# A change to a kernel

A Trainium2 kernel in raw Bass. Each change is traced through the code before it is run; then its result is given, and at the end why.

## The inputs

From the reference program:

~~~python
D_MODEL = 1024
BATCH = 1
SEQ = 128
DEPTH = 2
DEC_BATCH = 1
DEC_SEQ = 512
PAST_LEN = 256
GRID_W = 64
D_MIX = D_MODEL
N_DIFF_HEADS = 4
DIFF_HEAD_DIM = 64
DIFF_V_DIM = 2 * DIFF_HEAD_DIM
D_DIFF_QK = N_DIFF_HEADS * 2 * DIFF_HEAD_DIM
D_DIFF = N_DIFF_HEADS * DIFF_V_DIM
N_MLA_HEADS = 4
MLA_NOPE_DIM = 64
MLA_ROPE_DIM = 32
MLA_V_DIM = 128
Q_LORA = 256
KV_LORA = 128
D_MLA = N_MLA_HEADS * MLA_V_DIM
D_IN_PROJ = 2 * D_DIFF_QK + D_DIFF + Q_LORA + KV_LORA + MLA_ROPE_DIM
D_FF = 2816
N_EXPERTS = 8
TOP_K = 2
D_FF_EXPERT = 1408
N_DENSE = (DEPTH + 1) // 2
N_MOE = DEPTH // 2
ROPE_THETA = 10000.0
RMS_EPS = 1e-6
Q_BLOCK = 128
kernel_name = "hymba_diffmla_diffusion_step"
~~~

The reference program's inputs, by name, type and shape:

~~~text
x_prompt: float32 [1, 128, 1024]
x_sample: float32 [1, 512, 1024]
cache_diff_k: float32 [1, 2, 256, 4, 128]
cache_diff_v: float32 [1, 2, 256, 4, 128]
cache_mla_ckv: float32 [1, 2, 256, 128]
cache_mla_krope: float32 [1, 2, 256, 32]
c: float32 [1, 1024]
c_ctx: float32 [1024]
w_ada: float32 [2, 1024, 6144]
b_ada: float32 [2, 6144]
norm_mix_g: float32 [2, 1024]
norm_ffn_g: float32 [2, 1024]
w_in: float32 [2, 1024, 1952]
mla_q_norm_g: float32 [2, 256]
mla_kv_norm_g: float32 [2, 128]
w_uq: float32 [2, 256, 384]
w_uk: float32 [2, 128, 256]
w_uv: float32 [2, 128, 512]
diff_lq1: float32 [2, 64]
diff_lk1: float32 [2, 64]
diff_lq2: float32 [2, 64]
diff_lk2: float32 [2, 64]
diff_subln_g: float32 [2, 128]
w_o: float32 [2, 1024, 1024]
w_gate: float32 [1, 1024, 2816]
w_up: float32 [1, 1024, 2816]
w_down: float32 [1, 2816, 1024]
router: float32 [1, 1024, 8]
moe_w_gate: float32 [1, 8, 1024, 1408]
moe_w_up: float32 [1, 8, 1024, 1408]
moe_w_down: float32 [1, 8, 1408, 1024]
final_norm_g: float32 [1024]
~~~

## The kernel

This version passes the check below. Parts that the changes do not touch are left out, as marked.

~~~python
import math
from contextlib import ExitStack
import numpy as np
import concourse.bass as bass
from concourse import mybir
P = 128
D_MODEL, KC = 1024, 8
N_LAT, N_PROMPT = 512, 128
T = N_LAT + N_PROMPT
TX = T + 2
TT = T // P
PAST = 256
NKEY = PAST + T
KT = NKEY // P
LAT_KEYS = PAST + N_LAT
DEPTH = 2
HEADS, HD = 4, 64
QL, KVL, ROPE, NOPE = 256, 128, 32, 64
MQK = NOPE + ROPE
D_FF, FC = 2816, 22
NE, D_FFE, FCE = 8, 1408, 11
# ... lines 22 to 24 left out
D_SCALE, M_SCALE = HD ** -0.5, MQK ** -0.5
ITEMS = HEADS * TT
V_BADA, V_MIX, V_FFN, V_FIN, V_QN, V_KVN, V_SUB = 0, 96, 112, 128, 136, 140, 142
NV = 144
RING, RING_F = 3, 2048
SUBS_KEPT, SUB_F = 2, 1024
TH = T // 2
# ... lines 32 to 34 left out
CHUNKS = [(0, 448), (448, 896), (896, 1408)]
BLK = [(0, 3), (3, 7), (7, 11)]
DCH = 512
# ... lines 38 to 83 left out
    + [("ffn", k) for k in range(8)]
def sq_at(l, kind, k):
# ... lines 86 to 91 stand in the diff
    def m(label, sem, val):
        main[label] = len(main_freed)
        main_freed.append((sem, val))
    def x(label, sem, val):
        aux[label] = len(aux_freed)
        aux_freed.append((sem, val))
# ... lines 98 to 101 left out
    for l in range(DEPTH):
# ... lines 103 to 116 left out
        for r in range(8):
            x(("rot", l, r), "rot_used", 9 * l + r + 1)
# ... lines 119 to 133 stand in the diff
        for d in range(KC):
            m(("o", l, d), "x_upd", (24 if l else 0) + d + 1)
# ... lines 136 to 155 left out
MAIN, AUX, MAIN_FREED, AUX_FREED = plan()
# ... lines 157 to 159 left out
    def add(label, piece, ks, cs, group, sem="main_done"):
        labels.append(label)
        value = {"main_done": MAIN, "aux_done": AUX}[sem][group] + 1 if sem != "down_first" else group
# ... lines 163 to 194 left out
    for label in SUB_AT:
# ... lines 196 to 202 left out
SUB_SLOT, SUB_LAST = sub_slots()
def piece_freed(n):
# ... lines 205 to 212 stand in the diff
    return (1, M_TURN[i]) if i in M_TURN else None
def turns_before(i):
    return sum(turn_at(j) is not None for j in range(i))
N_TURN = 2 * TT
def build(nc, d):
# ... lines 218 to 231 left out
    with ctx:
# ... lines 233 to 235 left out
        def sem(name):
            sems[name] = ctx.enter_context(nc.semaphore(name))
            return sems[name]
# ... lines 239 to 248 left out
        cos_d, sin_d = sb("cos_d", [P, N_LAT]), sb("sin_d", [P, N_LAT])
        cos_m, sin_m = sb("cos_m", [P, N_LAT]), sb("sin_m", [P, N_LAT])
        swap_d, swap_m = sb("swap_d", [P, P]), sb("swap_m", [P, P])
        ident, ones, before = sb("ident", [P, P]), sb("ones", [P, P]), sb("before", [P, P])
# ... lines 253 to 261 left out
        stat = sb("stat", [P, ITEMS, 7])
# ... lines 263 to 274 left out
        AR = ATT + 2 * 512 + RING * RING_F + SMALL_W + KC * TX + 2 * SUBS_KEPT * SUB_F
        HT = KC * TX
# ... lines 277 to 279 left out
        arena = zone[:, HT:HT + AR]
# ... lines 281 to 285 left out
        k_t = cut(4 * NKEY, "p (h n) -> p h n", h=4)
        q_t = cut(4 * T, "p (h n) -> p h n", h=4)
        v_n = cut(4 * NKEY, "p (t n) -> p t n", t=KT)
# ... lines 289 to 291 left out
        e_buf = cut(4 * LAT_KEYS, "p (s m n) -> p s m n", s=2, m=2)
        pt_buf = cut(2 * LAT_KEYS, "p (s k n) -> p s k n", s=2, k=6)
        rtmp = cut(1024, "p (s n) -> p s n", s=2)
# ... lines 295 to 298 left out
        wkr = cut(KC * ROPE, "p (k n) -> p k n", k=KC)
        kr_raw = cut(T)
        h_split_at, sub_at = at[0], at[0] + KC * TX
        ada_row0 = arena[:, 15360:17408].rearrange("p (u n) -> p u n", u=4)
        e_at = 4 * NKEY + 4 * T + 4 * NKEY + NKEY + 2 * T + NKEY
# ... lines 304 to 309 stand in the diff
        f32r = mybir.dt.float32r
        d_tok = arena[:, h_split_at + 4 * TX:h_split_at + 4 * TX + 4 * T].rearrange("p (t h n) -> p t h n", t=TT, h=4)
        m_tok = rtmp.rearrange("p s (h n) -> p s h n", h=4)
# ... lines 313 to 368 left out
        ps = ctx.enter_context(nc.psum_tensor("ps", [P, 8 * 512], f32))
        def pair(n):
            return ps[:, 1024 * n:1024 * n + T]
        def main_pair(label):
            return pair(MAIN[label] % 3)
        AUXP = pair(3)
        def halves(ap):
            return ap.rearrange("p (c n) -> p c n", c=2)[:, :, 0:TH]
        def main_halves(label):
            n = MAIN[label] % 3
            return halves(ps[:, 1024 * n:1024 * n + 1024])
# ... lines 380 to 384 left out
        layer_w_in, cache_k_in, cache_v_in, cache_c_in = ([sem(f"{n}{l}") for l in range(DEPTH)] for n in
                                                          ("layer_w_in", "cache_k_in", "cache_v_in", "cache_c_in"))
        kr_copied, kr_summed, kr_rotated, kr_done, uq_out = (sem(n) for n in ("kr_copied", "kr_summed", "kr_rotated", "kr_done", "uq_out"))
        main_done, aux_done = sem("main_done"), sem("aux_done")
# ... lines 389 to 392 left out
        late_turned = sem("late_turned")
# ... lines 394 to 402 stand in the diff
        mid_bank = sem("mid_bank")
# ... lines 404 to 423 left out
        y_out, kv_out = sem("y_out"), sem("kv_out")
# ... lines 425 to 444 left out
        def sub_raw(q):
# ... lines 446 to 449 left out
            src = ring[:, n % RING, 0:kk * w].rearrange("p (k n) -> p k n", k=kk)
            return src[:, k0:k1, c0:c1], (w_in_ring[n % RING], 16 * (n // RING + 1))
        def sub_of(part, q):
            _, (k0, k1), (c0, c1), _ = SUBS[q]
            n, slot = (k1 - k0) * (c1 - c0), SUB_SLOT[q]
            shared, own = ((sub_hi, own_hi), (sub_lo, own_lo))[part]
# ... lines 456 to 463 stand in the diff
            return turned_at(f) + 768
        def item(i):
            qt, h = divmod(i, HEADS)
# ... lines 467 to 480 left out
        def _(sp):
# ... lines 482 to 487 left out
            def piece(n):
# ... lines 489 to 496 left out
                if kind[0] == "in":
                    src, c, w, kk = w_in[kind[1]], kind[2], kind[3], KC
                elif kind[0] == "o":
                    src, c, w, kk = w_o[kind[1]], kind[2] * 256, 256, KC
                elif kind[0] in ("gate", "up"):
                    src, c, w, kk = (w_gate if kind[0] == "gate" else w_up)[0], kind[1] * 256, 256, KC
                else:
                    js = FF_HALF[kind[1]]
                    src, c, w, kk = w_down[0, :, js[0]:js[-1] + 1, :], kind[2] * P, P, len(js)
# ... lines 506 to 526 left out
            def expert_piece(e, n):
# ... lines 528 to 530 left out
                else:
                    src = (m_up if u == "up" else m_gate)[:, bass.ds(e * KC + k0, k1 - k0), CHUNKS[c][0]:CHUNKS[c][1]]
# ... lines 533 to 566 left out
        def _(pool):
            steps_done = [0]
            def link(ins):
                steps_done[0] += 1
                ins.then_inc(pool_step, 1)
                pool.wait_ge(pool_step, steps_done[0])
# ... lines 573 to 575 left out
            def rope_item(l, r):
                n = 9 * l + r
                src = raw[:, n % 2, :]
# ... lines 579 to 584 left out
            for l in range(DEPTH):
# ... lines 586 to 594 left out
                pool.wait_ge(cache_c_in[l], 16 * N_CACHE_C)
                pool.wait_ge(kv_out, 16 * 4 * (l + 1))
# ... lines 597 to 602 stand in the diff
            pool.wait_ge(late_rows_done, PAIRS_BEFORE[1] + len(ADA_PAIRS[1]))
# ... lines 604 to 631 left out
        def _(act):
# ... lines 633 to 646 left out
            def sub_hi_part(q):
                raw_w, arrival = sub_raw(q)
                act.wait_ge(*arrival)
                if SUB_LAST[q] is not None:
                    wait_named(act, SUBS[SUB_LAST[q]][3])
                nc.scalar.activation(sub_of(HI, q), raw_w, ACT.Copy).then_inc(t_hi, 1)
            def modulate(n, l, which, split=True, ks=range(KC)):
                for k in ks:
                    act.wait_ge(xn_ready, 8 * n + k + 1)
                    s0 = 0 if which == 0 else 24
                    for c, (a, b) in enumerate(((0, N_LAT), (N_LAT, T))):
                        ins = nc.scalar.activation(h_t[:, k, a:b], h_t[:, k, a:b], ACT.Identity,
                                                   bias=mod[:, l, s0 + k, c:c + 1],
                                                   scale=gain[:, l, which, k, c:c + 1])
                    ins.then_inc(h_ready, 1)
                    if split:
                        act.wait_ge(h_ready, 8 * n + k + 1)
                        nc.scalar.activation(h_hi[:, k, 0:T], h_t[:, k, :], ACT.Copy).then_inc(h_hi_ready, 1)
            def raw_item(l, r):
                n = 9 * l + r
                act.wait_ge(main_done, MAIN[("rope", l, r)] + 1)
# ... lines 668 to 678 stand in the diff
                    for k in range(KC):
# ... lines 680 to 682 left out
                    sub_hi_part(q)
# ... lines 684 to 714 left out
                for g in range(0 if l else 3):
                    src = main_halves(("lora", l, g))
# ... lines 717 to 726 left out
                nc.scalar.activation(halves(kr_raw), main_halves(("kr", l)), ACT.Copy).then_inc(kr_copied, 1)
# ... lines 728 to 730 left out
                raw_item(l, 1)
                sub_hi_part(q + 6)
                root(4 * l + 3)
                for r in range(2, 8):
# ... lines 735 to 741 stand in the diff
                act.dma_start(d["new_k"][l], k_t[:, :, NKEY - N_PROMPT:NKEY]).then_inc(kv_out, 16)
                act.wait_ge(kr_done, l + 1)
# ... lines 744 to 759 stand in the diff
                            act.wait_ge(lat_normed, 2 * l + 2)
# ... lines 761 to 767 stand in the diff
                    def values_out(i):
                        it = base + i
                        qt, h, _ = item(i)
                        act.wait_ge(pv_done, it + 1)
                        src = ps[:, values_at(f):values_at(f) + P]
                        if f == 0:
                            nc.scalar.activation(d_tok[:, qt, h, :], src, ACT.Copy).then_inc(pv_evac, 1)
                            return
                        if i == 0:
                            act.wait_ge(rope_done, 9 * l + 9)
                        if h == 0 and qt >= 2:
                            act.wait_ge(o_turned, N_TURN * l + TT + qt - 1)
                        act.wait_ge(inv_ready, ITEMS * l + i + 1)
                        nc.scalar.activation(m_tok[:, qt % 2, h, :], src, ACT.Copy, scale=stat[:, i, 4:5]).then_inc(pv_evac, 1)
                    def squares(i):
                        qt, h, _ = item(i)
                        act.wait_ge(pv_evac, base + i + 1)
                        nc.scalar.activation(sq[:, i % 2, 0:P], d_tok[:, qt, h, :], ACT.Square,
                                             accum_out=stat[:, i, 6:7]).then_inc(head_sq, 1)
                    exps(0)
                    start()
                    for i in range(ITEMS):
# ... lines 790 to 795 stand in the diff
                            values_out(i - 1)
                        o = turned_at(f)
                        nc.scalar.activation(pt_buf[:, it % 2, 0:nt, :], ps[:, o:o + nt * P].rearrange("p (k n) -> p k n", k=nt),
                                             ACT.Copy).then_inc(pt_ready, 1)
                        if f == 0 and i:
                            squares(i - 1)
                        between(i)
# ... lines 803 to 824 stand in the diff
                    act.wait_ge(aux_done, AUX[("uv tail", l)] + 1)
                    for n in range(2):
                        nc.scalar.activation(v_n[:, KT - 2 + n, :], ps[:, 3072 + 512 * n:3584 + 512 * n],
                                             ACT.Copy).then_inc(vm_ready, 1)
                def turned_hi(f, tt, n):
                    act.wait_ge(o_turned, N_TURN * l + n + 1)
                    nc.scalar.activation(h_hi[:, 4 * f:4 * f + 4, tt * P:(tt + 1) * P],
# ... lines 832 to 837 stand in the diff
                q = SUB_AT[("o", l, 0)]
                sub_hi_part(q)
                turned_hi(1, TT - 1, N_TURN - 1)
                sub_hi_part(q + 1)
                if l:
                    for c in range(2):
                        act.wait_ge(main_done, MAIN[("shift_row", c)] + 1)
                        o = 1024 * (MAIN[("shift_row", c)] % 3)
                        nc.scalar.activation(shift_row[c], ps[:, o:o + 1024], ACT.Copy).then_inc(shift_row_ready, 1)
# ... lines 847 to 926 left out
                def ahead(*ns):
                    for n in ns:
                        if not (last and n >= NPC):
                            piece_hi(s, n)
# ... lines 931 to 986 left out
        def _(dve):
            steps_done = [0]
            def link(ins):
                steps_done[0] += 1
                ins.then_inc(dve_step, 1)
                dve.wait_ge(dve_step, steps_done[0])
# ... lines 993 to 1010 left out
            def sub_rest(q):
                raw_w, arrival = sub_raw(q)
                dve.wait_ge(*arrival)
                dve.wait_ge(t_hi, q + 1)
                nc.vector.tensor_tensor(sub_of(LO, q), raw_w, sub_of(HI, q).bitcast(f32),
                                        ALU.subtract).then_inc(t_split, 1)
# ... lines 1017 to 1088 left out
            def rot(l, r):
                n = 9 * l + r
                if n == 0:
                    dve.wait_ge(const_in, 16 * 9)
# ... lines 1093 to 1099 stand in the diff
                    dve.wait_ge(const_in, 16 * 9)
                dve.wait_ge(main_done, MAIN[("kr_sum", l)] + 1)
                kr_ps = main_pair(("kr_sum", l))[rows]
                nc.vector.tensor_copy(kr_t[rows, PAST + N_LAT:NKEY], kr_ps[:, N_LAT:T])
                nc.vector.tensor_tensor(kr_t[rows, PAST:PAST + N_LAT], kr_ps[:, 0:N_LAT], cos_m[rows, :], ALU.mult).then_inc(kr_summed, 1)
                dve.wait_ge(aux_done, AUX[("kr_rot", l)] + 1)
                nc.vector.tensor_tensor(kr_raw[rows, 0:N_LAT], AUXP[rows, 0:N_LAT], sin_m[rows, :], ALU.mult).then_inc(kr_rotated, 1)
                dve.wait_ge(kr_rotated, l + 1)
# ... lines 1108 to 1125 stand in the diff
                for a, b, bank, c in ((0, TH, 0, 0), (TH, N_LAT, 1, 0), (N_LAT, T, 1, 1)):
                    src = ps[:, o + 512 * bank + a - TH * bank:o + 512 * bank + b - TH * bank]
                    ins = nc.vector.scalar_tensor_tensor(x_t[:, d_, a:b], src, mod[:, l, g0 + d_, c:c + 1],
                                                         x_t[:, d_, a:b], ALU.mult, ALU.add)
                ins.then_inc(x_upd, 1)
            for l in range(DEPTH):
# ... lines 1132 to 1167 left out
                dve.wait_ge(aux_done, AUX[("norm", l, "cq")] + 1)
                nc.vector.tensor_scalar(rb[:], AUXP, 1.0 / QL, EPS, ALU.mult, ALU.add).then_inc(var_ready, 1)
                dve.wait_ge(std_ready, 4 * l + 3)
                link(nc.vector.reciprocal(rb[:], rb[:]))
# ... lines 1172 to 1174 left out
                                                         rb[:], ALU.mult, ALU.mult)
                ins.then_inc(lat_normed, 1)
# ... lines 1177 to 1183 stand in the diff
                        dve.wait_ge(main_done, MAIN[("vd", l, v)] + 1)
                        src = main_pair(("vd", l, v))[:, 0:256]
                    else:
                        dve.wait_ge(aux_done, AUX[("vd tail", l)] + 1)
                        src = ps[:, 3072 + 512 * (v - 8):3328 + 512 * (v - 8)]
                    nc.vector.tensor_copy(v_n[:, 2 + t, 256 * half:256 * half + 256], src).then_inc(vd_ready, 1)
# ... lines 1190 to 1192 left out
                rot(l, 7)
                sub_rest(q + 13)
                sub_rest(q + 14)
                for v in range(2, 8):
                    vd(v)
                def attention(f, between, start=lambda: None):
                    base = (2 * l + f) * ITEMS
# ... lines 1200 to 1208 stand in the diff
                        nk = LAT_KEYS if item(i)[2] else N_PROMPT
                        dve.wait_ge(exp_done, it + 1)
                        if f:
                            nc.vector.reciprocal(stat[:, i, 4:5], stat[:, i, 2:3]).then_inc(inv_ready, 1)
                            return
                        link(nc.vector.reciprocal(stat[:, i, 4:5], stat[:, i, 3:4]))
                        link(nc.vector.scalar_tensor_tensor(stat[:, i, 5:6], stat[:, i, 2:3], neg_lam[:, l:l + 1],
                                                            stat[:, i, 4:5], ALU.mult, ALU.mult))
                        e1 = e_buf[:, b, 0, 0:nk]
                        nc.vector.scalar_tensor_tensor(e1, e_buf[:, b, 1, 0:nk], stat[:, i, 5:6], e1,
                                                       ALU.mult, ALU.add).then_inc(p_ready, 1)
                    maxes(0)
                    maxes(1)
                    start()
                    for i in range(ITEMS):
                        combine(i)
                        if i + 2 < ITEMS:
                            maxes(i + 2)
                        between(i)
# ... lines 1228 to 1249 stand in the diff
                    a = slice(tt * P, (tt + 1) * P)
                    lo, hi = h_lo[:, 4 * f:4 * f + 4, a], h_hi[:, 4 * f:4 * f + 4, a].bitcast(f32)
                    if f == 0:
                        ins = nc.vector.scalar_tensor_tensor(lo, src, subg[:, l:l + 1], hi, ALU.mult, ALU.subtract)
                    else:
                        ins = nc.vector.tensor_tensor(lo, src, hi, ALU.subtract)
# ... lines 1256 to 1258 left out
                    add_bias(l, 2 * ADA_PAIRS[l][2 * v][0][1], 8, ps[:, ADA_AT:ADA_AT + 16]).then_inc(mod_late, 1)
                def late_rows_turned(u):
# ... lines 1261 to 1269 stand in the diff
                    if i % 5 == 3:
# ... lines 1271 to 1275 left out
                attention(1, beside)
# ... lines 1277 to 1454 left out
                def ahead(*ns):
                    for n in ns:
                        if not (last and n >= NPC):
                            piece_lo(s, n)
# ... lines 1459 to 1546 left out
        def _(pe):
            LAT, PRM = slice(0, N_LAT), slice(N_LAT, T)
# ... lines 1549 to 1625 left out
            for l in range(DEPTH):
# ... lines 1627 to 1668 left out
                def rot(r):
# ... lines 1670 to 1676 stand in the diff
                    o = 1024 * (MAIN[("kr", l)] % 3)
# ... lines 1678 to 1740 left out
                for v in range(8):
                    value_tile(v).then_inc(main_done, 1)
                    if v == 0:
# ... lines 1744 to 1757 stand in the diff
                            if lat:
                                parts = ((512, 768), (0, 512)) if m == 0 else ((256, 768), (0, 256))
                                for n, (a, z) in enumerate(parts):
                                    if m == 1 and n == 1:
                                        pe.wait_ge(mid_bank, HEADS * (TT - 1) * l + i + 1)
                                    ins = nc.tensor.matmul(ps[:, o + 768 * m + a:o + 768 * m + z], q, k_t[r0:r1, h, a:z],
                                                           start=True, stop=True)
# ... lines 1765 to 1771 stand in the diff
                        it = base + i
                        if f == 0:
                            pe.wait_ge(p_ready, ITEMS * l + i + 1)
                        else:
                            pe.wait_ge(exp_done, it + 1)
                        if i:
                            pe.wait_ge(pt_ready, it)
                        if i > 1:
                            pe.wait_ge(pv_evac, it - 1)
# ... lines 1781 to 1784 left out
                    def values(i):
                        it = base + i
                        qt, h, lat = item(i)
                        pe.wait_ge(pt_ready, it + 1)
                        if i:
                            pe.wait_ge(pv_evac, it)
                        kts = range(6) if lat else (KT - 1,)
                        o = values_at(f)
                        for n, kt in enumerate(kts):
                            ins = nc.tensor.matmul(ps[:, o:o + P], pt_buf[:, it % 2, n, :], v_n[:, kt, h * P:(h + 1) * P],
                                                   start=n == 0, stop=n == len(kts) - 1)
                        ins.then_inc(pv_done, 1)
                    scores(0)
# ... lines 1798 to 1803 stand in the diff
                        if i == 0:
                            values_ready()
# ... lines 1806 to 1808 left out
                        beside(i)
                    values(ITEMS - 1)
                pe.wait_ge(rope_done, 9 * l + 8)
                pe.wait_ge(vd_ready, 10 * l + 8)
                pe.wait_ge(cache_k_in[l], 16)
                pe.wait_ge(cache_v_in[l], 16)
                pe.wait_ge(rot_used, 9 * l + 8)
                def last_value_tiles():
# ... lines 1817 to 1852 stand in the diff
                                               start=True, stop=True)
                    ins.then_inc(aux_done, 1)
                def turn_out(f, tt, n):
                    if n:
                        pe.wait_ge(o_split, N_TURN * l + n)
                    if f == 0:
                        pe.wait_ge(tok_normed, TT * l + tt + 1)
                    else:
                        pe.wait_ge(pv_evac, (2 * l + 1) * ITEMS + HEADS * (tt + 1))
                    for h in range(HEADS):
                        src = d_tok[:, tt, h, :] if f == 0 else m_tok[:, tt % 2, h, :]
# ... lines 1864 to 1876 left out
                def first(i):
                    if i % 5 == 1 and i > 1:
                        late_turn(i // 5 - 1)
                def beside(i):
                    if i % 5 in (2, 4):
# ... lines 1882 to 1888 stand in the diff
                pe.wait_ge(pv_evac, (2 * l + 2) * ITEMS)
# ... lines 1890 to 2101 left out
    out["cos_m"], out["sin_m"] = np.tile(c, (HEADS, 1)), np.tile(s, (HEADS, 1))
# ... lines 2103 to 2156 left out
~~~

## The check

Each version is built for the chip and then run in the instruction-level simulator with its race detector on. The run must end, and the outputs must be finite and agree with the reference within bounds. A version can fail by a data race, a semaphore race, a deadlock, NaN or inf, wrong values, a read of memory that it has not written, or a refusal by the build. The simulator fills memory that was never written with NaN and refuses most reads of bytes that still belong to an earlier tile.

## Change 1, to the kernel above

~~~diff
--- before.py
+++ after.py
@@ -86,6 +86,7 @@
     if l == DEPTH:
         return DEPTH * len(SQ_LAYER) + k
     return l * len(SQ_LAYER) + SQ_LAYER.index((kind, k))
+VM_ACT = KT - 2
 def plan():
     main, aux = {}, {}
     main_freed, aux_freed = [], []
@@ -119,15 +120,14 @@
         for v in range(2 * TT - 2):
             m(("vd", l, v), "vd_ready", 10 * l + v + 1)
         x(("vd tail", l), "vd_ready", 10 * l + 10)
-        x(("rot", l, 8), "rot_used", 9 * l + 9)
-        m(("rope", l, 8), "raw_ready", 9 * l + 9)
+        m(("rope", l, 8), "rot_used", 9 * l + 9)
+        for g in range(2):
+            m(("uk", l, g), "km_ready", 4 * l + 2 * g + 2)
         for g in range(2):
             m(("uq", l, g), "uq_out", 2 * l + g + 1)
-        for g in range(2):
-            m(("uk", l, g), "km_ready", 4 * l + 2 * g + 2)
         for v in range(KT - 2):
-            m(("uv", l, v), "vm_ready", KT * l + v + 1)
-        x(("uv tail", l), "vm_ready", KT * (l + 1))
+            m(("uv", l, v), *(("vm_early", 2 * l + v + 1) if v < 2 else ("vm_ready", VM_ACT * l + v - 1)))
+        x(("uv tail", l), "vm_ready", VM_ACT * (l + 1))
         if l:
             for c in range(2):
                 m(("shift_row", c), "shift_row_ready", c + 1)
@@ -205,8 +205,8 @@
     if PIECES[n][0] == "ada":
         return "w_used", sum(p[0] == "ada" for p in PIECES[:n + 1])
     return "t_split", max(q for q, sub in enumerate(SUBS) if sub[0] == PIECES[n]) + 1
-D_TURN = {tt + 1: tt for tt in range(TT)}
-M_TURN = {4 * tt + 6: tt for tt in range(TT - 1)}
+D_TURN = {tt + 2: tt for tt in range(TT)}
+M_TURN = {max(4 * tt + 6, 7): tt for tt in range(TT - 1)}
 def turn_at(i):
     if i in D_TURN:
         return 0, D_TURN[i]
@@ -304,6 +304,7 @@
         lora_raw = arena[:, e_at:e_at + 3 * T].rearrange("p (c n) -> p c n", c=3)
         pt_at = e_at + 4 * LAT_KEYS
         raw = arena[:, pt_at:pt_at + 2 * T].rearrange("p (s n) -> p s n", s=2)
+        raw_m = arena[:, pt_at + P:pt_at + P + T]
         sil = sq
         cmp_a, cmp_b = (arena[:, sub_at + i * TT * NE * NE:sub_at + (i + 1) * TT * NE * NE].rearrange(
             "p (t a b) -> p t a b", t=TT, a=NE) for i in range(2))
@@ -394,9 +395,9 @@
         sq_ready, sq_used, acc_ready = sem("sq_ready"), sem("sq_used"), sem("acc_ready")
         var_ready, std_ready, xn_ready, h_ready = sem("var_ready"), sem("std_ready"), sem("xn_ready"), sem("h_ready")
         head_sq, hvar_ready, hstd_ready, tok_normed = (sem(n) for n in ("head_sq", "hvar_ready", "hstd_ready", "tok_normed"))
-        lora_ready, raw_ready, rot_used, rope_part, rope_done = (sem(n) for n in ("lora_ready", "raw_ready", "rot_used", "rope_part", "rope_done"))
-        lat_normed = sem("lat_normed")
-        vd_ready, km_ready, vm_ready, kr_spread = sem("vd_ready"), sem("km_ready"), sem("vm_ready"), sem("kr_spread")
+        lora_ready, raw_ready, rot_used, rope_done = (sem(n) for n in ("lora_ready", "raw_ready", "rot_used", "rope_done"))
+        lat_normed, rot_m_done, prompt_q = sem("lat_normed"), sem("rot_m_done"), sem("prompt_q")
+        vd_ready, km_ready, vm_ready, vm_early, kr_spread = (sem(n) for n in ("vd_ready", "km_ready", "vm_ready", "vm_early", "kr_spread"))
         scores_done, max_ready, exp_done, p_ready = (sem(n) for n in ("scores_done", "max_ready", "exp_done", "p_ready"))
         tr_done, pt_ready, pv_done, pv_evac, inv_ready = (sem(n) for n in ("tr_done", "pt_ready", "pv_done", "pv_evac", "inv_ready"))
         o_turned, o_hi, o_split = sem("o_turned"), sem("o_hi"), sem("o_split")
@@ -456,8 +457,15 @@
             t = shared[:, slot, 0:n] if slot < SUBS_KEPT else own[slot - SUBS_KEPT][:, 0:n]
             return t.rearrange("p (k n) -> p k n", k=k1 - k0)
         N_CACHE_C = 2
-        def score_at(f, it):
-            return (1536 if f == 0 else 1024) * (it % 2)
+        D_LAT = HEADS * (TT - 1)
+        def map_step(i):
+            return 768 if i < D_LAT + 2 else 384
+        def score_at(f, i):
+            if f:
+                return 1024 * (i % 2)
+            if i < D_LAT:
+                return 1536 * (i % 2)
+            return P * (i % 2) + (0 if i < D_LAT + 2 else 3200)
         def turned_at(f):
             return 3072 if f == 0 else 2048
         def values_at(f):
@@ -597,6 +605,9 @@
                 pool.wait_ge(scores_done, (2 * l + 1) * ITEMS)
                 for h in range(HEADS):
                     nc.gpsimd.tensor_copy(k_t[NOPE:MQK, h, :], kr_t[NOPE:MQK, :]).then_inc(kr_spread, 1)
+                pool.wait_ge(raw_ready, 9 * l + 9)
+                for h in range(HEADS):
+                    nc.gpsimd.tensor_copy(q_t[NOPE:MQK, h, N_LAT:T], raw_m[ROPE * h:ROPE * h + ROPE, N_LAT:T]).then_inc(prompt_q, 1)
                 if l == 0:
                     pool.wait_ge(main_done, MAIN[("o", 0, KC - 1)] + 1)
                     nc.gpsimd.memset(zeros, 0.0).then_inc(zeroed, 1)
@@ -668,11 +679,21 @@
                 if n >= 2:
                     act.wait_ge(rope_done, n - 1)
                     act.wait_ge(rot_used, n - 1)
-                if r < 8:
-                    nc.scalar.activation(halves(raw[:, n % 2, :]), main_halves(("rope", l, r)),
-                                         ACT.Copy, scale=1.0 if r < 4 else -D_SCALE).then_inc(raw_ready, 1)
-                else:
-                    nc.scalar.activation(raw[:, n % 2, :], main_pair(("rope", l, r)), ACT.Copy, scale=-M_SCALE).then_inc(raw_ready, 1)
+                nc.scalar.activation(halves(raw[:, n % 2, :]), main_halves(("rope", l, r)),
+                                     ACT.Copy, scale=1.0 if r < 4 else -D_SCALE).then_inc(raw_ready, 1)
+            def query_raw(l):
+                act.wait_ge(main_done, MAIN[("rope", l, 8)] + 1)
+                act.wait_ge(pv_done, 2 * l * ITEMS + D_LAT - 1)
+                if l:
+                    act.wait_ge(prompt_q, HEADS * l)
+                nc.scalar.activation(raw_m, main_pair(("rope", l, 8)), ACT.Copy, scale=-M_SCALE).then_inc(raw_ready, 1)
+            def query_nope(l, g):
+                act.wait_ge(scores_done, (2 * l + 1) * ITEMS)
+                act.wait_ge(main_done, MAIN[("uq", l, g)] + 1)
+                for c in range(2):
+                    ins = nc.scalar.activation(q_t[0:NOPE, 2 * g + c, :], main_pair(("uq", l, g))[NOPE * c:NOPE * c + NOPE, :],
+                                               ACT.Copy, scale=-M_SCALE)
+                ins.then_inc(uq_out, 1)
             for l in range(DEPTH):
                 q = SUB_AT[("lora", l, 0)]
                 if l == 0:
@@ -735,7 +756,10 @@
                     raw_item(l, r)
                     if r == 6:
                         act.wait_ge(lat_normed, 2 * l + 2)
-                    sub_hi_part(q + 5 + r)
+                        sub_hi_part(q + 11)
+                        sub_hi_part(q + 12)
+                    if r < 6:
+                        sub_hi_part(q + 5 + r)
                 for n in range(13, 15):
                     sub_hi_part(q + n)
                 act.wait_ge(rope_done, 9 * l + 8)
@@ -744,16 +768,18 @@
                 act.dma_start(d["new_kr"][l], kr_t[NOPE:MQK, NKEY - N_PROMPT:NKEY]).then_inc(kv_out, 16)
                 act.wait_ge(lat_normed, 2 * l + 1)
                 act.dma_start(d["new_ckv"][l], ckv_t[:, NKEY - N_PROMPT:NKEY]).then_inc(kv_out, 16)
-                def new_values_out(i):
+                def diff_between(i):
                     if i == 0:
                         act.wait_ge(vd_ready, 10 * l + 10)
                         act.dma_start(d["new_v"][l], v_n[:, KT - 1, :]).then_inc(kv_out, 16)
-                def attention(f, between, start=lambda: None):
+                    if i >= ITEMS - 2:
+                        query_nope(l, i - (ITEMS - 2))
+                def attention(f, between, start=lambda: None, ahead=lambda i: None):
                     base = (2 * l + f) * ITEMS
                     def exps(i):
                         it = base + i
                         nk = LAT_KEYS if item(i)[2] else N_PROMPT
-                        o = score_at(f, it)
+                        o = score_at(f, i)
                         if it >= 2:
                             act.wait_ge(tr_done, it - 1)
                         if f == 0 and i < 2:
@@ -761,7 +787,8 @@
                             act.wait_ge(rope_done, 9 * l + 8)
                         act.wait_ge(max_ready, it + 1)
                         for m in range(2 - f):
-                            ins = nc.scalar.activation(e_buf[:, it % 2, m, 0:nk], ps[:, o + 768 * m:o + 768 * m + nk], ACT.Exp,
+                            a = o + map_step(i) * m
+                            ins = nc.scalar.activation(e_buf[:, it % 2, m, 0:nk], ps[:, a:a + nk], ACT.Exp,
                                                        bias=stat[:, i, m:m + 1], scale=-1.0,
                                                        accum_out=stat[:, i, 2 + m:3 + m])
                         ins.then_inc(exp_done, 1)
@@ -790,6 +817,7 @@
                         it = base + i
                         if i + 1 < ITEMS:
                             exps(i + 1)
+                        ahead(i)
                         nt = 6 if item(i)[2] else 1
                         act.wait_ge(tr_done, it + 1)
                         if i:
@@ -803,22 +831,9 @@
                     values_out(ITEMS - 1)
                     if f == 0:
                         squares(ITEMS - 1)
-                attention(0, new_values_out)
-                raw_item(l, 8)
+                attention(0, diff_between, ahead=lambda i: query_raw(l) if i == D_LAT else None)
                 act.wait_ge(hvar_ready, l + 1)
-                nc.scalar.activation(stat[:, :, 5], stat[:, :, 5], ACT.Sqrt).then_inc(hstd_ready, 1)
-                act.wait_ge(scores_done, (2 * l + 1) * ITEMS)
-                for g in range(2):
-                    act.wait_ge(main_done, MAIN[("uq", l, g)] + 1)
-                    for c in range(2):
-                        ins = nc.scalar.activation(q_t[0:NOPE, 2 * g + c, :], main_pair(("uq", l, g))[NOPE * c:NOPE * c + NOPE, :],
-                                                   ACT.Copy, scale=-M_SCALE)
-                    ins.then_inc(uq_out, 1)
-                act.wait_ge(raw_ready, 9 * l + 9)
-                for h in range(HEADS):
-                    ins = nc.scalar.activation(q_t[NOPE:MQK, h, N_LAT:T], raw[ROPE * h:ROPE * h + ROPE, (9 * l + 8) % 2, N_LAT:T], ACT.Copy)
-                ins.then_inc(rope_part, 1)
-                for v in range(KT - 2):
+                for v in range(2, KT - 2):
                     act.wait_ge(main_done, MAIN[("uv", l, v)] + 1)
                     nc.scalar.activation(v_n[:, v, :], main_pair(("uv", l, v))[:, 0:512], ACT.Copy).then_inc(vm_ready, 1)
                 def last_values():
@@ -832,6 +847,8 @@
                                          ps[:, O_AT:O_AT + 512].rearrange("p (h n) -> p h n", h=4), ACT.Copy,
                                          scale=subg[:, l:l + 1] if f == 0 else 1.0).then_inc(o_hi, 1)
                 def heads_hi(i):
+                    if i == 0:
+                        nc.scalar.activation(stat[:, :, 5], stat[:, :, 5], ACT.Sqrt).then_inc(hstd_ready, 1)
                     if turn_at(i):
                         turned_hi(*turn_at(i), turns_before(i))
                 attention(1, heads_hi, last_values)
@@ -1093,7 +1110,7 @@
                 dve.wait_ge(aux_done, AUX[("rot", l, r)] + 1)
                 if n >= 2:
                     dve.wait_ge(rope_done, n - 1)
-                nc.vector.tensor_tensor(rtmp[:, n % 2, :], AUXP[:, 0:N_LAT], (sin_d if r < 8 else sin_m)[:], ALU.mult).then_inc(rot_used, 1)
+                nc.vector.tensor_tensor(rtmp[:, n % 2, :], AUXP[:, 0:N_LAT], sin_d[:], ALU.mult).then_inc(rot_used, 1)
             def key_rope(l):
                 rows = slice(NOPE, MQK)
                 if l == 0:
@@ -1108,18 +1125,29 @@
                 dve.wait_ge(kr_summed, l + 1)
                 nc.vector.tensor_tensor(kr_t[rows, PAST:PAST + N_LAT], kr_t[rows, PAST:PAST + N_LAT], kr_raw[rows, 0:N_LAT],
                                         ALU.add).then_inc(kr_done, 1)
-            def query_rope(l):
-                n = 9 * l + 8
-                dve.wait_ge(raw_ready, n + 1)
-                dve.wait_ge(rope_done, n)
-                link(nc.vector.tensor_tensor(rtmp[:, (n + 1) % 2, :], raw[:, n % 2, 0:N_LAT], cos_m[:], ALU.mult))
-                rot(l, 8)
-                dve.wait_ge(rot_used, n + 1)
-                dve.wait_ge(scores_done, (2 * l + 1) * ITEMS)
+            def query_cos(l):
+                dve.wait_ge(raw_ready, 9 * l + 9)
+                dve.wait_ge(rope_done, 9 * l + 8)
+                nc.vector.tensor_tensor(rtmp[:, 0, :], raw_m[:, 0:N_LAT], cos_m[:], ALU.mult)
+            def query_sin(l):
+                dve.wait_ge(rot_m_done, l + 1)
+                m = 1024 * (MAIN[("rope", l, 8)] % 3)
+                nc.vector.tensor_tensor(rtmp[:, 1, :], ps[:, m:m + N_LAT], sin_m[:], ALU.mult).then_inc(rot_used, 1)
+            def query_sum(l):
+                dve.wait_ge(rot_used, 9 * l + 9)
                 for h in range(HEADS):
                     rows = slice(ROPE * h, ROPE * h + ROPE)
                     ins = nc.vector.tensor_tensor(q_t[NOPE:MQK, h, 0:N_LAT], rtmp[rows, 0, :], rtmp[rows, 1, :], ALU.add)
                 ins.then_inc(rope_done, 1)
+            def latent_key(l, h):
+                if h == 0:
+                    dve.wait_ge(kv_out, 16 * 4 * (l + 1))
+                    dve.wait_ge(scores_done, (2 * l + 1) * ITEMS)
+                m = MAIN[("uk", l, h // 2)]
+                dve.wait_ge(main_done, m + 1)
+                src = ps[NOPE * (h % 2):NOPE * (h % 2) + NOPE, 1024 * (m % 3):1024 * (m % 3) + 1024]
+                nc.vector.tensor_copy(k_t[0:NOPE, h, :].rearrange("p (c n) -> p c n", c=2),
+                                      src.rearrange("p (c n) -> p c n", c=2)[:, :, 0:448]).then_inc(km_ready, 1)
             def residual(l, label, d_, g0):
                 dve.wait_ge(main_done, MAIN[label] + 1)
                 o = 1024 * (MAIN[label] % 3)
@@ -1177,7 +1205,10 @@
                 key_rope(l)
                 for r in range(6):
                     rot(l, r)
-                    sub_rest(q + 7 + r)
+                    if r < 5:
+                        sub_rest(q + 7 + r)
+                    if r == 4:
+                        sub_rest(q + 12)
                 def vd(v):
                     half, t = v // TT, v % TT
                     if v < 8:
@@ -1200,9 +1231,9 @@
                     def maxes(i):
                         it = base + i
                         nk = LAT_KEYS if item(i)[2] else N_PROMPT
-                        o = score_at(f, it)
+                        o, step = score_at(f, i), 768 if f else map_step(i)
                         dve.wait_ge(scores_done, it + 1)
-                        sc = ps[:, o:o + 768 * (2 - f)].rearrange("p (m n) -> p m n", n=768)
+                        sc = ps[:, o:o + step * (2 - f)].rearrange("p (m n) -> p m n", n=step)
                         nc.vector.tensor_reduce(stat[:, i, 0:2 - f], sc[:, :, 0:nk], AXX, ALU.min).then_inc(max_ready, 1)
                     def combine(i):
                         it, b = base + i, (base + i) % 2
@@ -1228,22 +1259,25 @@
                 def last_values():
                     vd(8)
                     vd(9)
-                attention(0, lambda i: None, last_values)
+                def diff_between(i):
+                    if i == D_LAT:
+                        query_cos(l)
+                    if i == D_LAT + 1:
+                        query_sin(l)
+                        latent_key(l, 0)
+                    if i == D_LAT + 2:
+                        latent_key(l, 1)
+                attention(0, diff_between, last_values)
+                latent_key(l, 2)
+                latent_key(l, 3)
+                query_sum(l)
                 dve.wait_ge(head_sq, ITEMS * (l + 1))
                 s1, ss, var = stat[:, :, 2], stat[:, :, 6], stat[:, :, 5]
                 link(nc.vector.scalar_tensor_tensor(var, s1, EPS, s1, ALU.mult, ALU.mult))
                 nc.vector.scalar_tensor_tensor(var, ss, 1.0 / P, var, ALU.mult, ALU.add).then_inc(hvar_ready, 1)
-                query_rope(l)
-                dve.wait_ge(hstd_ready, l + 1)
-                link(nc.vector.reciprocal(ss, var))
-                for h in range(HEADS):
-                    if h == 0:
-                        dve.wait_ge(kv_out, 16 * 4 * (l + 1))
-                    m = MAIN[("uk", l, h // 2)]
-                    dve.wait_ge(main_done, m + 1)
-                    src = ps[NOPE * (h % 2):NOPE * (h % 2) + NOPE, 1024 * (m % 3):1024 * (m % 3) + 1024]
-                    nc.vector.tensor_copy(k_t[0:NOPE, h, :].rearrange("p (c n) -> p c n", c=2),
-                                          src.rearrange("p (c n) -> p c n", c=2)[:, :, 0:448]).then_inc(km_ready, 1)
+                for v in range(2):
+                    dve.wait_ge(main_done, MAIN[("uv", l, v)] + 1)
+                    nc.vector.tensor_copy(v_n[:, v, :], main_pair(("uv", l, v))[:, 0:512]).then_inc(vm_early, 1)
                 def turned_lo(f, tt, n):
                     dve.wait_ge(o_hi, N_TURN * l + n + 1)
                     src = ps[:, O_AT:O_AT + 512].rearrange("p (h n) -> p h n", h=4)
@@ -1261,9 +1295,12 @@
                     dve.wait_ge(late_rows_done, PAIRS_BEFORE[l] + u + 1)
                     nc.vector.transpose(ada_rows_t[:, u % 2], ps[:, ADA_AT:ADA_AT + 512]).then_inc(late_rows, 1)
                 def beside(i):
-                    if i < TT:
-                        nc.vector.tensor_tensor(d_tok[:, i], d_tok[:, i],
-                                                stat[:, HEADS * i:HEADS * i + HEADS, 6].unsqueeze(2).to_broadcast([P, HEADS, P]),
+                    if i == 1:
+                        dve.wait_ge(hstd_ready, l + 1)
+                        link(nc.vector.reciprocal(ss, var))
+                    if 1 <= i <= TT:
+                        nc.vector.tensor_tensor(d_tok[:, i - 1], d_tok[:, i - 1],
+                                                stat[:, HEADS * (i - 1):HEADS * i, 6].unsqueeze(2).to_broadcast([P, HEADS, P]),
                                                 ALU.mult).then_inc(tok_normed, 1)
                     if turn_at(i - 1):
                         turned_lo(*turn_at(i - 1), turns_before(i - 1))
@@ -1670,7 +1707,7 @@
                     n = 9 * l + r
                     claim_aux(("rot", l, r))
                     pe.wait_ge(raw_ready, n + 1)
-                    nc.tensor.matmul(AUXP[:, LAT], (swap_d if r < 8 else swap_m)[:], raw[:, n % 2, LAT], start=True, stop=True).then_inc(aux_done, 1)
+                    nc.tensor.matmul(AUXP[:, LAT], swap_d[:], raw[:, n % 2, LAT], start=True, stop=True).then_inc(aux_done, 1)
                 def key_part():
                     claim_main(("kr", l))
                     pe.wait_ge(layer_w_in[l], 16 * N_LAYER_W)
@@ -1744,14 +1781,16 @@
                         rot(6)
                     if v == 1:
                         rot(7)
-                def attention(f, last_values, values_ready, beside, first=lambda i: None):
+                def attention(f, last_values, values_ready, beside, first=lambda i: None, ahead=lambda i: None):
                     base = (2 * l + f) * ITEMS
                     def scores(i):
                         it = base + i
                         qt, h, lat = item(i)
                         if it >= 2:
                             pe.wait_ge(exp_done, it - 1)
-                        o = score_at(f, it)
+                        if f == 0 and i == D_LAT + 2:
+                            pe.wait_ge(pt_ready, base + D_LAT)
+                        o = score_at(f, i)
                         rows = [(0, HD), (HD, P)] if f == 0 else [(0, MQK)]
                         for m, (r0, r1) in enumerate(rows):
                             q = q_t[r0:r1, h, qt * P:(qt + 1) * P]
@@ -1765,7 +1804,8 @@
                                     if f == 0 and m == 0 and n == 0:
                                         ins.then_inc(mid_bank, 1)
                             else:
-                                ins = nc.tensor.matmul(ps[:, o + 768 * m:o + 768 * m + P], q, k_t[r0:r1, h, LAT_KEYS:NKEY],
+                                a = o + map_step(i) * m
+                                ins = nc.tensor.matmul(ps[:, a:a + P], q, k_t[r0:r1, h, LAT_KEYS:NKEY],
                                                        start=True, stop=True)
                         ins.then_inc(scores_done, 1)
                     def transposes(i):
@@ -1798,6 +1838,7 @@
                     scores(1)
                     last_values()
                     for i in range(ITEMS):
+                        ahead(i)
                         if i + 2 < ITEMS:
                             scores(i + 2)
                         first(i)
@@ -1817,36 +1858,59 @@
                     claim_aux(("vd tail", l))
                     value_tile(8)
                     value_tile(9).then_inc(aux_done, 1)
-                attention(0, last_value_tiles, lambda: pe.wait_ge(vd_ready, 10 * l + 10), lambda i: None)
-                pe.wait_ge(exp_done, (2 * l + 1) * ITEMS)
-                pe.wait_ge(lat_normed, 2 * l + 2)
-                for label, c in ((("rope", l, 8), 2), (("uq", l, 0), 0), (("uq", l, 1), 1)):
+                def latent_query(label, c):
                     out = claim_main(label)
                     for k in range(2):
                         ins = both(out, wuq[:, k, c * P:(c + 1) * P], cq_t[:, k, :], k == 0, k == 1)
                     ins.then_inc(main_done, 1)
-                pe.wait_ge(pv_evac, (2 * l + 1) * ITEMS)
-                rot(8)
-                pe.wait_ge(cache_c_in[l], 16 * N_CACHE_C)
-                for g in range(2):
+                def query_rot():
+                    pe.wait_ge(raw_ready, 9 * l + 9)
+                    o = 1024 * (MAIN[("rope", l, 8)] % 3)
+                    nc.tensor.matmul(ps[:, o:o + N_LAT], swap_m[:], raw_m[:, LAT], start=True, stop=True).then_inc(rot_m_done, 1)
+                def latent_keys(g):
                     claim_main(("uk", l, g))
                     o = 1024 * (MAIN[("uk", l, g)] % 3)
                     for c in range(2):
                         ins = nc.tensor.matmul(ps[:, o + 512 * c:o + 512 * c + 448], wuk[:, g * P:(g + 1) * P],
                                                ckv_t[:, 448 * c:448 * c + 448], start=True, stop=True)
                     ins.then_inc(main_done, 1)
-                for v in range(KT - 2):
+                def latent_values(v):
                     o = 1024 * (MAIN[("uv", l, v)] % 3)
                     claim_main(("uv", l, v))
                     nc.tensor.matmul(ps[:, o:o + 512], ckv_t[:, v * P:(v + 1) * P], wuv, start=True, stop=True).then_inc(main_done, 1)
+                def diff_ahead(i):
+                    if i == D_LAT:
+                        pe.wait_ge(cache_c_in[l], 16 * N_CACHE_C)
+                        latent_keys(0)
+                def diff_first(i):
+                    if i == D_LAT - 1:
+                        pe.wait_ge(exp_done, 2 * l * ITEMS + D_LAT)
+                        pe.wait_ge(lat_normed, 2 * l + 2)
+                        latent_query(("rope", l, 8), 2)
+                    if i == D_LAT + 1:
+                        pe.wait_ge(exp_done, 2 * l * ITEMS + D_LAT + 2)
+                        latent_keys(1)
+                def diff_beside(i):
+                    if i == D_LAT:
+                        query_rot()
+                    if i in (D_LAT + 1, D_LAT + 2):
+                        latent_query(("uq", l, i - D_LAT - 1), i - D_LAT - 1)
+                    if i == D_LAT + 3:
+                        latent_values(0)
+                attention(0, last_value_tiles, lambda: pe.wait_ge(vd_ready, 10 * l + 10), diff_beside, diff_first, diff_ahead)
+                for v in range(1, KT - 2):
+                    latent_values(v)
                 pe.wait_ge(rope_done, 9 * l + 9)
-                pe.wait_ge(rope_part, l + 1)
+                pe.wait_ge(prompt_q, HEADS * (l + 1))
                 pe.wait_ge(uq_out, 2 * (l + 1))
-                pe.wait_ge(vm_ready, KT * (l + 1) - 2)
+                pe.wait_ge(vm_early, 2 * (l + 1))
+                pe.wait_ge(vm_ready, VM_ACT * (l + 1) - 2)
+                pe.wait_ge(exp_done, (2 * l + 1) * ITEMS)
                 pe.wait_ge(km_ready, 4 * (l + 1))
                 pe.wait_ge(kr_spread, 4 * (l + 1))
                 def last_value_rows():
                     claim_aux(("uv tail", l))
+                    pe.wait_ge(pv_evac, (2 * l + 1) * ITEMS)
                     for n in range(2):
                         v = KT - 2 + n
                         ins = nc.tensor.matmul(ps[:, 3072 + 512 * n:3584 + 512 * n], ckv_t[:, v * P:(v + 1) * P], wuv,
@@ -1882,7 +1946,7 @@
                         late_ada(2 * (i // 5) + (i % 5 == 4))
                     if turn_at(i):
                         turn_out(*turn_at(i), turns_before(i))
-                attention(1, last_value_rows, lambda: pe.wait_ge(vm_ready, KT * (l + 1)), beside, first)
+                attention(1, last_value_rows, lambda: pe.wait_ge(vm_ready, VM_ACT * (l + 1)), beside, first)
                 late_turn(ITEMS // 5 - 1)
                 turn_out(1, TT - 1, N_TURN - 1)
                 pe.wait_ge(exp_done, (2 * l + 2) * ITEMS)
~~~

### Trace

1. The hunks, in order.
- `VM_ACT = KT - 2` = 5. `plan()`: ("rope", l, 8) is now freed by `rot_used`; "uk" comes before "uq"; uv 0 and 1 are freed by `vm_early`.
- `D_TURN` gives 2..6 and `M_TURN` gives 7, 10, 14, 18.
- `raw_m` is a new view at `pt_at + P`. New semaphores are `rot_m_done`, `prompt_q` and `vm_early`; `rope_part` goes.
- `score_at` now takes the item index, and `map_step` is new. These move prompt scores within PSUM.
- Pool: copies the prompt query rows from `raw_m`.
- ACT: `query_raw` and `query_nope` move into attention 0, the Sqrt moves into attention 1, and sub_hi order changes.
- DVE: query_rope is split into cos, sin and sum; `latent_key` moves earlier; uv 0 and 1 are copied here; the reciprocal moves to i == 1.
- PE: latent projections move into the last items of attention 0, with `query_rot` into the rope pair.

2. `raw_m` aliases `pt_buf`. Slot 0 is columns 0..767 from `pt_at`, and `raw_m` takes 128..767. Item 14 is the last latent user of slot 0; items 16 and 18 use only columns 0..127. `query_raw` waits pv_done ≥ 40l + 15, which covers items 0..14. The next latent transpose copy belongs to attention 1, and PE waits `prompt_q`, `rope_done` and `uq_out` before starting it. Bytes and readers are covered. For layer 1 the write waits `prompt_q` ≥ 4, so layer 0's Pool reads are finished too.

3. Can the new interleaving lock up? At PE i=15, first waits exp_done of items 0..15; ACT issues exps(15) in its i=14 trip. At i=16, scores(18) waits exp_done through item 16 and pt_ready through item 15, both from ACT's i=15 trip, which needs tr_done(15) and pv_done(14), both issued by PE at i=15. ACT's ahead(16) waits the rope product from i=15. DVE's between(16) waits that raw data. PE's beside(16) waits it too, then gives `rot_m_done`, which DVE's between(17) waits. At beside(17), uq 0 needs the rope pair freed by `rot_used`, which comes from that sin step. At beside(18), uq 1 needs uk 0 freed: `km_ready` 4l+2 comes at the end of DVE's i=18 trip, which needs exps(18) from ACT's i=17. At beside(19), uv 0 needs `km_ready` 4l+4, which comes after DVE's loop; combine(19) needs exps(19) from ACT's i=18, whose between(18) waits uq 0, already issued. No cycle appears.

4. Early overwrites of `k_t`, `q_t` and `v_n`. `latent_key(l, 0)` waits scores_done (2l+1)·20 and the four `kv_out` DMAs. `query_nope` waits the same scores, and so does Pool. DVE copies uv 0 into `v_n[:, 0, :]` after waiting head_sq for all items, so values(19) is past; that value product reads only row KT-1 anyway. This closes.

5. Norm and turns. DVE writes var, then ACT waits `hvar_ready` before attention 1 starts overwriting stat column 2. Sqrt runs in heads_hi(0), and DVE waits `hstd_ready` at i == 1. `tok_normed` for tt is given at i = tt+1 and used by turn_out at tt+2. M turns: item 4tt+3 is evacuated before 4tt+6. No hazard was found.

6. Now the score banks. A bank is 512 fp32. Old prompt items: even at 0 and 768 (banks 0, 1), odd at 1536 and 2304 (banks 3, 4). New values:
- item 16: 0..127 and 768..895, banks 0 and 1.
- item 17: 128..255 and 896..1023, banks 0 and 1.
- item 18: 3200..3327 and 3584..3711, banks 6 and 7.
- item 19: 3328..3455 and 3712..3839, banks 6 and 7.

Bytes are disjoint, the item 19 view ends at 3328+768 = 4096, in bounds, and the two row tiles of each item stay in different banks. But both score slots now share banks.

7. Does anything order scores(17) against the readers of item 16? PE issues scores(17) in its i=15 trip behind `pe.wait_ge(exp_done, it - 1)`, that is items 0..15. DVE's maxes(16) follows combine(14), waits only scores_done for item 16, and reads banks 0 and 1 on all 128 partitions. No wait in scores(17) names max_ready(16). In between, PE waits p_ready(14), given before maxes(16), and pt_ready(13). So a PE write into bank 0 and a DVE read of bank 0 are unordered. Then exps(16) on ACT waits max_ready(16) but not scores(17) or maxes(17): DVE may read item 17 while ACT reads item 16 in the same bank. The Trainium skill's PSUM page says any two engines on one bank and quadrant at once collide, even on disjoint columns and even read against read.

8. Does the wait before scores(18) help? `pe.wait_ge(pt_ready, base + D_LAT)` covers item 15's transposed copy, and ACT's strict FIFO puts values_out(14) before it. That closes entry into banks 6 and 7. Afterwards combine(16) gives `p_ready`, and DVE's next instruction is maxes(18), reading 3200.. in bank 6 and 3584.. in bank 7. The same `p_ready` releases transposes(16), which write 3072..3199, bank 6. Its other waits are pt_ready and pv_evac of earlier items. Nothing makes the transpose wait for max_ready(18). Likewise values(15) writes 3840.. in bank 7, beside the same DVE read. ACT's reads of 3072 and 3840 also stand beside DVE's reads of items 18 and 19. This pair is released by one event, so overlap is likely.

9. Is bank separation something this kernel depends on? The `mid_bank` wait separates byte-disjoint writes of two row tiles within bank 1, and old slots 0 and 1536 begin on separate banks. In attention 1, slots use banks 0-1 and 2-3, with turned and values in banks 4-5. Only the changed items mix slots and engines in a bank.

10. Main pairs: the rope, uk and uq pair numbers depend on unprinted parts of `plan()`. Whether rope 8 avoids pair 0 while items 16 and 17 live there cannot be settled here.

11. Weighing: the waits are acyclic, aliases and overwrites are covered, and operands are legal on their engines. The forecast is a PSUM bank conflict. The remaining doubt is whether the race check goes by bank or only by bytes.

Verdict before the run: it fails with a data race (chance of passing: 32 in 100).

### Result

The version failed with a data race.

~~~text
PsumBankConflict: PSUM bank conflict (core 0): PE WRITE(ps) and the earlier DVE READ(ps) both use PSUM bank 0, partitions 0-31, and nothing orders them: the earlier instruction is DVE instruction #148 and engine PE is only synchronized with DVE instructions through #147.
Prior Instruction I-3225 : DVE TensorReduce wait:S[scores_done]>=17 out=[dt.float32@stat_set+112:[[140, 128], [1, 2]]] in=[dt.float32@ps_set:[[4096, 128], [768, 2], [1, 128]]] op=AluOpType.min axis=AxisListType.X  update:S[max_ready]++1
Current Instruction I-6566 :  PE Matmult wait:S[exp_done]>=16 out=[dt.float32@ps_set+128:[[4096, 128], [1, 128]]] in=[dt.float32@zone_set+6800:[[41376, 64], [1, 128]], dt.float32@zone_set+9872:[[41376, 64], [1, 128]]] start_tensor_calc=True stop_tensor_calc=True tile_size=(64, 128) tile_position=(0, 0) 
~~~

## Trying a fix

Step 7 found this. PE matmul I-6566 is map 0 of `scores(17)` at `ps` column 128; DVE instruction #148, I-3225, is `maxes(16)`. Its wait `exp_done` >= 16 stops at item 15. Step 8's pair in banks 6 and 7 has the same cause and is moved too.

~~~diff
--- before.py
+++ after.py
@@ -460,5 +460,5 @@
         D_LAT = HEADS * (TT - 1)
         def map_step(i):
-            return 768 if i < D_LAT + 2 else 384
+            return 768
         def score_at(f, i):
             if f:
@@ -466,5 +466,5 @@
             if i < D_LAT:
                 return 1536 * (i % 2)
-            return P * (i % 2) + (0 if i < D_LAT + 2 else 3200)
+            return 0
         def turned_at(f):
             return 3072 if f == 0 else 2048
@@ -1789,6 +1789,6 @@
                         if it >= 2:
                             pe.wait_ge(exp_done, it - 1)
-                        if f == 0 and i == D_LAT + 2:
-                            pe.wait_ge(pt_ready, base + D_LAT)
+                        if f == 0 and i > D_LAT:
+                            pe.wait_ge(exp_done, it)
                         o = score_at(f, i)
                         rows = [(0, HD), (HD, P)] if f == 0 else [(0, MQK)]
@@ -1888,12 +1888,12 @@
                         pe.wait_ge(lat_normed, 2 * l + 2)
                         latent_query(("rope", l, 8), 2)
-                    if i == D_LAT + 1:
-                        pe.wait_ge(exp_done, 2 * l * ITEMS + D_LAT + 2)
+                    if i == D_LAT + 2:
+                        pe.wait_ge(exp_done, (2 * l + 1) * ITEMS)
                         latent_keys(1)
                 def diff_beside(i):
                     if i == D_LAT:
                         query_rot()
-                    if i in (D_LAT + 1, D_LAT + 2):
-                        latent_query(("uq", l, i - D_LAT - 1), i - D_LAT - 1)
+                    if i in (D_LAT + 2, D_LAT + 3):
+                        latent_query(("uq", l, i - D_LAT - 2), i - D_LAT - 2)
                     if i == D_LAT + 3:
                         latent_values(0)
~~~

All four prompt items use banks 0 and 1, each written after the previous item's exps, hence after its maxes. Banks 6 and 7 return to transposes and values. `exps(i + 1)` needs only PE's trip i - 1, so the waits have no cycle; "uk" 1 now follows item 19's exps, with both "uq" after it in main order. The remaining risk is the pair numbers, likely 1, 2, 0 for rope 8, uk 0 and uk 1, or a fault hidden behind this one. Chance of passing: 77 in 100.

The patched version passed the check.

The pass confirms that the new waits end without a deadlock and that no bank conflict is left in the simulator; the patched version was not run on a chip. The patch cures the fault. It gives up the overlap of neighbouring prompt items' scores, and issues "uk" 1 and both "uq" one trip later.

The forecast's "each written after the previous item's exps" is false for item 16: its `exp_done` wait reaches item 14, enough because item 15 lies in banks 3 to 5. The pair numbers were guessed from left-out lines. No hunk was tested alone.

## Why change 1 failed

The deciding rule is in the message: two engines' accesses to one PSUM bank and partitions must be ordered, even at different bytes.

In the passing kernel the same wait sufficed: odd prompt items stood at 1536 and 2304, banks 3 and 4, and a slot was reused only after its own exp.

A run on a chip could go wrong: the PSUM page says overlapping TensorE and VectorE accesses to one bank and quadrant raise `PSUM_COLLISION`, with reads mostly returning wrong data. The chip case is not run.

The trace in hindsight. The forecast before the first run was right. Step 7 decided it and names the reported pair.

The message settles step 11's doubt: the checker goes by bank, since reads at 0 and 768 and a write at 128 share no bytes.

Step 8's second fault, in banks 6 and 7, was not run to. The patched version lacks it, because its prompt scores all lie in banks 0 and 1. Its "overlap is likely" is a timing guess.

Step 3 placed tr_done(15) and pv_done(14) in PE's i=15 trip through left-out lines. Step 10 rested on unprinted `plan()` lines; the pass fits a rope pair other than pair 0 but prints no pair number.

To carry over. When a change packs two PSUM score slots closer together, compute each slot's banks. Where two slots share a bank on the same partitions, check that any two accesses by different engines are ordered, directly or through a chain of waits, and count a read against a read too. Waits that cover only reuse of the same slot are enough by themselves only while the slots stand in separate banks or on different quadrants.
